# A change to a kernel

A Trainium2 kernel in Tile. Each change is traced through the code before it is run; then its result is given, and at the end why.

## The inputs

From the reference program:

~~~python
D_MODEL = 1024
BATCH = 1
SEQ = 256
DEPTH = 2
GRID_W = 64
CTX_LEN = 256
D_FF = 2816
N_MOD = 9
N_BRANCH = 3
FOURIER_GROUPS = 4
FOURIER_CH = 64
RET_HEADS = 6
RET_QK = 32
RET_V = 64
RET_CHUNK = 128
DIFF_HEADS = 6
DIFF_QK = 32
DIFF_V = 64
Q_BLOCK = 128
ROPE_BASE = 10000.0
EPS = 1e-6
F_W = FOURIER_GROUPS * FOURIER_CH
RET_QW = RET_HEADS * RET_QK
RET_VW = RET_HEADS * RET_V
DIFF_QW = DIFF_HEADS * 2 * DIFF_QK
DIFF_VW = DIFF_HEADS * DIFF_V
D_IN = F_W + 2 * RET_QW + 2 * RET_VW + 2 * DIFF_QW + DIFF_VW + N_BRANCH * D_MODEL
kernel_name = "hybrid_fourier_retention_diffattn_dit"
_drawn_inputs = setup_inputs
def setup_inputs(seed: int = 0) -> dict:
    key = jax.random.key(seed)
    ks = jax.random.split(key, 20)
    f32 = jnp.float32
    def nrm(k, shape, scale):
        return jax.random.normal(k, shape, f32) * scale
    base_logit = jnp.log(2.0 ** (5.0 + jnp.arange(RET_HEADS, dtype=f32)) - 1.0)
    return {
        "x": nrm(ks[0], (BATCH, SEQ, D_MODEL), 1.0),
        "c": nrm(ks[1], (BATCH, D_MODEL), 1.0),
        "ctx": nrm(ks[2], (BATCH, CTX_LEN, D_MODEL), 1.0),
        "c_ctx": nrm(ks[3], (D_MODEL,), 1.0),
        "w_ada": nrm(ks[4], (DEPTH, D_MODEL, N_MOD * D_MODEL), 0.5 * D_MODEL ** -0.5),
        "b_ada": nrm(ks[5], (DEPTH, N_MOD * D_MODEL), 0.02),
        "norm_g": 1.0 + nrm(ks[6], (DEPTH, 3, D_MODEL), 0.02),
        "ffn_w1": nrm(ks[7], (DEPTH, 2, D_MODEL, D_FF), D_MODEL ** -0.5),
        "ffn_w3": nrm(ks[8], (DEPTH, 2, D_MODEL, D_FF), D_MODEL ** -0.5),
        "ffn_w2": nrm(ks[9], (DEPTH, 2, D_FF, D_MODEL), D_FF ** -0.5),
        "w_in": nrm(ks[10], (DEPTH, D_MODEL, D_IN), D_MODEL ** -0.5),
        "ret_decay_logit": base_logit + nrm(ks[11], (DEPTH, 2, RET_HEADS), 0.01),
        "diff_lambda": nrm(ks[12], (DEPTH, 4, DIFF_QK), 0.1),
        "diff_subln": 1.0 + nrm(ks[13], (DEPTH, DIFF_V), 0.02),
        "w_branch_f": nrm(ks[14], (DEPTH, F_W, D_MODEL), F_W ** -0.5),
        "w_branch_r": nrm(ks[15], (DEPTH, RET_VW, D_MODEL), RET_VW ** -0.5),
        "w_branch_d": nrm(ks[16], (DEPTH, DIFF_VW, D_MODEL), DIFF_VW ** -0.5),
        "w_out": nrm(ks[17], (DEPTH, D_MODEL, D_MODEL), D_MODEL ** -0.5),
        "final_g": 1.0 + nrm(ks[18], (D_MODEL,), 0.02),
    }
def setup_inputs(seed=0):
    import zlib
    import numpy as np
    out = dict(_drawn_inputs(seed))
    spreads = {}
    factors = {'norm_g': 5.538, 'diff_subln': 26.972, 'final_g': 8.547}
    for name, (base, spread) in spreads.items():
        noise = np.random.default_rng([zlib.crc32(name.encode()), seed]).standard_normal(out[name].shape)
        drawn = base * np.exp(spread * noise) if base else spread * noise
        out[name] = jnp.asarray(drawn.astype(out[name].dtype))
    for name, factor in factors.items():
        out[name] = (out[name] * factor).astype(out[name].dtype)
    return out
~~~

## The kernel

This version passes the check below. Parts that the changes do not touch are left out, as marked.

~~~python
import math
from contextlib import ExitStack, contextmanager
from itertools import zip_longest
import numpy as np
import concourse.bass as bass
import concourse.tile as tile
from concourse import mybir
from concourse._compat import with_exitstack
F32 = mybir.dt.float32
F32R = mybir.dt.float32r
AF = mybir.ActivationFunctionType
ALU = mybir.AluOpType
AX = mybir.AxisListType
P = 128
D = 1024
KD = D // P
L = 256
NTOK = 2 * L
DEPTH = 2
DFF = 2816
KF = DFF // P
NMOD = 9
GRID_W = 64
HEADS = 6
QK = 32
DV = 64
EPS = 1e-6
SCALE = QK ** -0.5
O_F, O_RQ, O_RK, O_RV, O_RG, O_DQ, O_DK, O_DV, O_GT = 0, 256, 448, 640, 1024, 1408, 1792, 2176, 2560
# ... lines 30 to 33 left out
    def swap(half):
        m = np.zeros((P, P), f32)
        for p in range(P):
            m[p ^ half, p] = 1.0
        return m
    out["k_perm"] = np.stack([swap(16), swap(8)], 1)
    def inv(dim):
        return (10000.0 ** (-(np.arange(0, dim, 2, dtype=f32) / f32(dim)).astype(np.float64))).astype(f32)
# ... lines 42 to 67 left out
def dit_kernel(ctx: ExitStack, tc: tile.TileContext, I: dict, out: bass.AP):
    nc = tc.nc
    v, s, te, gp, sy = nc.vector, nc.scalar, nc.tensor, nc.gpsimd, nc.sync
    const = ctx.enter_context(tc.tile_pool(name="const", bufs=1))
    sm = ctx.enter_context(tc.tile_pool(name="sm", bufs=2))
    wr = ctx.enter_context(tc.tile_pool(name="wr", bufs=5))
    wh = ctx.enter_context(tc.tile_pool(name="wh", bufs=4))
    xp = ctx.enter_context(tc.tile_pool(name="xp", bufs=1, side="right"))
    ctx.enter_context(tc.tile_pool(name="padr", bufs=1, side="right")).tile([P, 8], F32, name="padr")
    hp = ctx.enter_context(tc.tile_pool(name="hp", bufs=1, side="right"))
    tz = ctx.enter_context(tc.tile_pool(name="tz", bufs=1, side="right"))
    sp = ctx.enter_context(tc.tile_pool(name="sp", bufs=1, side="right"))
    ps = ctx.enter_context(tc.tile_pool(name="ps", bufs=2, space=bass.MemoryType.PSUM))
    def zone(i, dt=F32):
        return tz.tile([P, 3 * D], dt, tag=f"t{i}", name=f"zone{i}")
    def half_zone(i, dt=F32):
        return sp.tile([P, 3 * NTOK], dt, tag=f"v{i}", name=f"half{i}")
    def weight_places(n):
        z = [zone(i, F32R).rearrange("p (a k n) -> p a k n", a=3, k=4) for i in range(2)]
        if n == 2:
            return [(z[0][:, 0], z[0][:, 1]), (z[1][:, 0], z[1][:, 1])]
        return [(z[0][:, i], z[1][:, i]) for i in range(n)]
    def psum(name):
        return ps.tile([P, 2, 512], F32, tag="ps", name=name)
    def psum_bg(name):
        return ps.tile([P, 2, 512], F32, tag="psf", name=name)
    def cload(name, shape):
        t = const.tile(shape, F32, name=name)
        sy.dma_start(t, I[name])
        return t
    xin = ExitStack()
    xi = xin.enter_context(tc.tile_pool(name="xin", bufs=1))
# ... lines 100 to 105 left out
    def load_tokens(t):
        sy.dma_start(xr[t], I["x" if t < 2 else "ctx"][0, (t % 2) * P:(t % 2 + 1) * P, :])
    load_tokens(0)
    ident = cload("k_ident", [P, P])
    rows = sm.tile([P, L], F32, tag="sq", name="rows")[0:72, 0:P]
    sy.dma_start(rows[0:8], I["c"].rearrange("b (k p) -> (b k) p", p=P))
    sy.dma_start(rows[8:16], I["c_ctx"].rearrange("(k p) -> k p", p=P))
    load_tokens(1)
    sy.dma_start(rows[16:64], I["norm_g"].rearrange("l n (k p) -> (l n k) p", p=P))
    sy.dma_start(rows[64:72], I["final_g"].rearrange("(k p) -> k p", p=P))
    ones = const.tile([P, P], F32, name="ones")
    v.memset(ones, 1.0 / D)
    bones = const.tile([P, P], F32, name="bones")
# ... lines 119 to 121 left out
    ones32 = const.tile([P, 32], F32, name="ones32")
    v.memset(ones32, 1.0)
    warm = const.tile([P, 1], F32, name="warm")
    eps = const.tile([P, 1], F32, name="eps")
    v.memset(eps, EPS)
    X = [xp.tile([P, KD, NTOK], F32, tag="x", name="xT")]
    dram = ctx.enter_context(tc.tile_pool(name="dram", bufs=1, space=bass.MemoryType.DRAM))
    colT = const.tile([P, 72], F32, name="colT")
    cs = const.tile([P, KD, 2], F32, name="cs")
# ... lines 131 to 133 left out
    for l in range(DEPTH):
        modT.append(const.tile([P, NMOD, KD, 2], F32, name=f"modT{l}"))
        biasT.append(const.tile([P, NMOD * KD], F32, name=f"biasT{l}"))
    amod = [const.tile([P, 3, KD, 2], F32, name=f"amod{l}") for l in range(DEPTH)]
    gmod = [const.tile([P, 3, KD, 2], F32, name=f"gmod{l}") for l in range(DEPTH)]
    def load_bias(l):
        br = sm.tile([P, L], F32, tag="sq", name=f"brow{l}")[0:72, 0:P]
        sy.dma_start(br, I["b_ada"][l].rearrange("(k p) -> k p", p=P))
        def turned():
            pb = psum_bg(f"pb{l}")
            te.transpose(pb[:, 0, 0:72], br, ident[0:72, 0:72])
            v.tensor_copy(biasT[l], pb[:, 0, 0:72])
        return turned
    def modulated(l, m):
        if m % 3 == 1:
            n = m // 3
            v.scalar_tensor_tensor(amod[l][:, n], modT[l][:, m], 1.0, ng[:, l, n].unsqueeze(2).to_broadcast([P, KD, 2]),
                                   op0=ALU.add, op1=ALU.mult)
        if m in (2, 5, 8):
            v.tensor_scalar_mul(gmod[l][:, (2, 8, 5).index(m)], modT[l][:, m], 0.5)
    def ada_first(q, c32):
        ws = []
        for k in range(0, KD, 2):
            ws.append(last_wada if q == 3 and k == KD - 2 else
                      xi.tile([P, 2, 2, L], F32, tag="wada", name="wada", bufs=15))
            for m in range(2):
                sy.dma_start(ws[-1][:, :, m], rowsof(I["w_ada"][0], k, 2, m * D + q * L, L))
        yield
        pa = psum_bg(f"pa{q}")
# ... lines 163 to 173 left out
        k2 = slice(2 * q, 2 * q + 2)
        v.tensor_tensor(modT[0][:, 0:2, k2], pa[:, 1, 0:P].rearrange("p (m b r) -> p m b r", m=2, b=2)[:, :, :, 0:2],
                        biasT[0][:, 0:16].rearrange("p (m k) -> p m k", m=2)[:, :, k2].unsqueeze(3)
                        .to_broadcast([P, 2, 2, 2]), ALU.add)
        v.scalar_tensor_tensor(amod[0][:, 0, k2], modT[0][:, 1, k2], 1.0,
                               ng[:, 0, 0, k2].unsqueeze(2).to_broadcast([P, 2, 2]), op0=ALU.add, op1=ALU.mult)
        yield
    def ada_load(l, m, k):
        w = wr.tile([P, D], F32, tag="wr", name="wada")
        (gp if l or m < 6 or m == 8 else sy).dma_start(w, I["w_ada"][l, k * P:(k + 1) * P, m * D:(m + 1) * D])
        return w
    held = [False]
    def ada(mods, pool, made=None):
        steps = [(l, m, k) for l, m in mods for k in range(KD)]
        ahead = ada_load(*steps[0]) if steps else None
        for n, (l, m, k) in enumerate(steps):
            w, ahead = ahead, ada_load(*steps[n + 1]) if n + 1 < len(steps) else None
            if k == 0:
                acc = pool.tile([P, 2, D], F32, tag="aacc", name="aacc")
            for t in range(2):
                if k == 0:
                    v.tensor_scalar_mul(acc[:, t], w, cs[:, k, t:t + 1])
                else:
                    v.scalar_tensor_tensor(acc[:, t], w, cs[:, k, t:t + 1], acc[:, t], op0=ALU.mult, op1=ALU.add)
            if k == KD - 1:
                pieces = ada_end(l, m, acc, pool)
                if made is None:
                    for _ in pieces:
                        pass
                else:
                    held[0] = True
                    made.append(pieces)
            yield
    def ada_end(l, m, acc, pool):
# ... lines 208 to 210 left out
        for q in range(4):
            te.matmul(pa[32 * q:32 * q + 32, 0, :], ones32, acc[:, q % 2, (q // 2) * 512:(q // 2 + 1) * 512],
                      start=True, stop=True, tile_position=(0, 32 * q))
        held[0] = False
        yield
        mrow = pool.tile([P, 512], F32, tag="mrow", name="mrow")
# ... lines 217 to 227 left out
    def background(n):
        while n > 0 and pending:
            try:
                next(pending[0])
                n -= 1
            except StopIteration:
                pending.pop(0)
    def weave(main, fill, share):
        due = 0.0
        live = True
        for _ in main:
            due += share
            while live and due >= 1:
                due -= 1
                live = next(fill, "end") != "end"
        for _ in fill:
            pass
    def load_raw(srcs, nk, n):
        raw = wr.tile([P, nk, n], F32, tag="wr", name="wraw")
        o = 0
        for src in srcs:
            wd = src.shape[-1]
            sy.dma_start(raw[:, :, o:o + wd], src)
            o += wd
        return raw
    def split(srcs, nk, n, own=None, eng=v):
        raw = load_raw(srcs, nk, n) if isinstance(srcs, list) else srcs
        if own:
            hi, lo = own[0][:, 0:nk], own[1][:, 0:nk]
        else:
            hi = wh.tile([P, nk, n], F32R, tag="whi", name="whi")
            lo = wh.tile([P, nk, n], F32R, tag="wlo", name="wlo")
        split_act(hi, lo, raw, eng)
        return hi, lo
    def rowsof(w, k0, nk, c0, n):
        return w[k0 * P:(k0 + nk) * P, c0:c0 + n].rearrange("(k p) n -> p k n", p=P)
    def mm3(o, wt, k, c0, x, start, stop):
        hi, lo = wt
        xh, xl = x
        a, b = hi[:, k, c0:c0 + P], lo[:, k, c0:c0 + P]
        te.matmul(o, a, xh, start=start, stop=False)
        te.matmul(o, a, xl, start=False, stop=False)
        te.matmul(o, b, xh, start=False, stop=stop)
    def split_act(hi, lo, src, eng=v):
        s.copy(hi, src)
        eng.tensor_tensor(lo, src, hi.bitcast(F32), ALU.subtract)
    def rsqrt(y, t, ms):
        s.activation(y, ms, AF.Abs_reciprocal_sqrt, bias=eps)
        v.scalar_tensor_tensor(t, ms, EPS, y, op0=ALU.add, op1=ALU.mult)
        v.scalar_tensor_tensor(t, t, -0.5, y, op0=ALU.mult, op1=ALU.mult)
        v.scalar_tensor_tensor(y, t, 1.5, y, op0=ALU.add, op1=ALU.mult)
    class Stats:
        def __init__(self, name):
            self.name, self.n, self.more = name, [0, 0], []
            self.acc = sm.tile([P, NTOK], F32, tag="acc", name=f"acc_{name}", bufs=1)
        def add(self, k, t, apart=False):
            c = slice(t * L, (t + 1) * L)
            if self.n[t] == 0:
                s.activation(self.acc[:, c], X[0][:, k, c], AF.Square)
            else:
                sq = sm.tile([P, L], F32, tag="sq", name="sq")
                s.activation(sq, X[0][:, k, c], AF.Square)
                if apart:
                    self.more.append(sq)
                else:
                    v.tensor_tensor(self.acc[:, c], self.acc[:, c], sq, ALU.add)
            self.n[t] += 1
        def close(self, t):
            c = slice(t * L, (t + 1) * L)
            assert self.n[t] == KD
            ms = psum_bg(f"ms_{self.name}{t}")[:, 0, 0:L]
            te.matmul(ms, ones, self.acc[:, c], start=True, stop=not self.more)
            for sq in self.more:
                te.matmul(ms, ones, sq, start=False, stop=True)
            tmp = sm.tile([P, L], F32, tag="sq", name="rtmp")
            rsqrt(self.acc[:, c], tmp, ms)
    class Norm:
        def __init__(self, name, l, n, nt):
            self.name, self.l, self.n, self.nt = name, l, n, nt
            self.raw, self.shift = {}, 80 if name == "m0" else 0
        def places(self):
            self.hi, self.lo = (hp.tile([P, KD * NTOK + 128], F32R, tag=x, name=f"{x}_{self.name}")
                                [:, self.shift:self.shift + KD * NTOK].rearrange("p (k n) -> p k n", k=KD)
                                for x in ("hhi", "hlo"))
        def scale(self, st, t, k):
            c = slice(t * L, (t + 1) * L)
            h = self.raw[t, k] = sm.tile([P, L], F32, tag="h", name="h", bufs=4)
            v.tensor_tensor(h, X[0][:, k, c], st.acc[:, c], ALU.mult)
        def parts(self, tks, quick=False):
            l, n = self.l, self.n
            for t, k in tks:
# ... lines 319 to 334 left out
        def done(self):
            with tc.issue_after(self.last_act.ins), tc.issue_after(self.last_dve.ins):
                yield
    class Entry(Norm):
        def __init__(self, name, l, n, nt, weights, accs, early=False):
            super().__init__(name, l, n, nt)
            self.weights, self.gets, self.accs, self.early = weights, accs, [], early
        def prepare(self, pool):
            self.places()
            self.chunks = self.weights()
            if self.early:
                self.xh, self.xl = (pool.tile([P, KD, L + 2], F32R, name=x) for x in ("xh", "xl"))
                split_act(self.xh[:, :, L:], self.xl[:, :, L:], modT[self.l][:, 3 * self.n])
                for k in range(KD - 2):
                    self.unscaled(k)
        def unscaled(self, k):
            h = sm.tile([P, L], F32, tag="h", name="h", bufs=4)
            v.tensor_scalar_mul(h, X[0][:, k, 0:L], amod[self.l][:, self.n, k, 0:1])
            split_act(self.xh[:, k, 0:L], self.xl[:, k, 0:L], h)
        def finish(self, st):
            self.cols = sm.tile([P, 2, 2], F32, tag="cols", name="cols", bufs=1)
            for i, acc in enumerate(self.accs):
                v.tensor_copy(self.cols[:, i], acc[:, :, L])
                v.tensor_tensor(X[0][:, 2 * i:2 * i + 2, L:], acc[:, :, 0:L],
                                st.acc[:, 0:L].unsqueeze(1).to_broadcast([P, 2, L]), ALU.mult)
        def gated(self, gt):
            for m in range(2):
                s.activation(gt[:, m], X[0][:, m, L:], AF.Silu, bias=self.cols[:, 0, m:m + 1])
            for m in range(2):
                v.scalar_tensor_tensor(gt[:, m], X[0][:, 2 + m, L:], self.cols[:, 1, m:m + 1], gt[:, m],
                                       op0=ALU.add, op1=ALU.mult)
        def product(self, t, k):
            c = slice(t * L, (t + 1) * L)
            hi, lo = self.hi, self.lo
            if self.early:
                c, hi, lo = slice(0, L + 2), self.xh, self.xl
            if not self.accs:
                self.accs = [get(name) for get, name, _ in self.gets]
            for acc, chunks, (_, _, tiles) in zip(self.accs, self.chunks, self.gets):
                wt, k0, _ = chunks[k // 4]
                for m in range(tiles):
                    mm3(acc[:, m, c], wt, k - k0, m * P, (hi[:, k, c], lo[:, k, c]), k == 0, k == KD - 1)
    class Output:
        def prepare(self, pool):
            self.xg = hp.tile([P, KD, L], F32, tag="hhi", name="xg")
            self.out = hp.tile([P, 2, D], F32, tag="hlo", name="ot")
            for k in range(KD - 2):
                self.scale(k)
        def scale(self, k):
            v.tensor_scalar_mul(self.xg[:, k], X[0][:, k, 0:L], fg[:, k:k + 1])
        def finish(self, st):
            pts = psum("pout"), psum_bg("pout")
            def turn(ks):
                for k in ks:
                    for t in range(2):
                        te.transpose(pts[t][:, k // 4, (k % 4) * P:(k % 4 + 1) * P], self.xg[:, k, t * P:(t + 1) * P], ident)
# ... lines 391 to 400 left out
            r = sm.tile([P, 2, 2], F32, tag="r", name="r", bufs=1)
# ... lines 402 to 411 left out
        eng = mybir.EngineType
# ... lines 413 to 456 left out
    def residual(gate, d, t, acc):
        c = slice(t * L, (t + 1) * L)
        v.scalar_tensor_tensor(X[0][:, d, c], acc, gate[:, d, t:t + 1], X[0][:, d, c],
                               op0=ALU.mult, op1=ALU.add)
    def product(acc, chunks, x, nt):
        last = chunks[-1][1] + chunks[-1][2] - 1
        for wt, k0, n in chunks:
            for k in range(n):
                for m in range(2):
                    mm3(acc[:, m, 0:nt], wt, k, m * P, (x[0][:, k0 + k, 0:nt], x[1][:, k0 + k, 0:nt]),
                        k0 + k == 0, k0 + k == last)
    def run(gen):
        for _ in gen:
            pass
    def load(w, kt, c0, r0=0, places=None):
        return [(split([rowsof(w, r0 + k, min(4, kt - k), c0, 2 * P)], min(4, kt - k), 2 * P,
                       places and places[k // 4]), k, min(4, kt - k))
                for k in range(0, kt, 4)]
# ... lines 475 to 480 left out
                def prod(t, d, a=0, b=KF):
                    c = slice(t * L, (t + 1) * L)
                    if a == 0:
                        accs[t, d] = (psum, psum_bg)[d]("py")[:, 0, 0:L]
                    for wt, k0, n in chunks:
                        for k in range(max(a - k0, 0), min(b - k0, n)):
                            mm3(accs[t, d], wt, k, d * P, (x[0][:, k0 + k, c], x[1][:, k0 + k, c]),
                                k0 + k == 0, k0 + k == kt - 1)
                def res(t, d):
                    residual(gate, 2 * cg + d, t, accs[t, d])
                    st.add(2 * cg + d, t, apart=(nt == L and d == 1))
# ... lines 492 to 507 left out
    def ffn_entry(l, f, nt):
        return Entry(f"f{l}{f}", l, 2 * f, nt, lambda: [load(w[l, f], KD, 0) for w in (I["ffn_w1"], I["ffn_w3"])],
                     [(psum, "p1", 2), (psum_bg, "p3", 2)], early=(nt == L))
    class Unit:
        def __init__(self, mm, prep, load=None, takes=0, gives=0, now=(), end=(), cost=1.0, need=None, first=None):
            self.mm, self.prep, self.load, self.takes, self.gives, self.first = mm, prep, load, takes, gives, first
            self.now, self.end, self.cost, self.need = now, end, cost, need
    def pipeline(units, fills, steps, total, made, first):
        eng = mybir.EngineType
# ... lines 517 to 519 left out
        def step():
            return next(steps, "end") != "end"
        def finish(everything=False):
            while made:
                if next(made[0], "end") == "end":
                    made.pop(0)
                if not everything:
                    return
        with tc.manual_schedule(engines={eng.PE, eng.DVE, eng.Activation}):
# ... lines 529 to 560 left out
            while step():
                pass
            finish(True)
    class Forms:
        def __init__(self, norm, spare, first):
# ... lines 566 to 571 left out
            self.w1 = sp.tile([P, NTOK], F32, tag="w1", name="w1")
            t = [x[:, 0:D].rearrange("p (k n) -> p k n", k=4) for x in self.half]
            t.append(spare)
            def whole(o, a, b):
                v.tensor_tensor(o, a.bitcast(F32), b.bitcast(F32), ALU.add)
            def neg(a, b):
                v.scalar_tensor_tensor(a, a, -1.0, b, op0=ALU.mult, op1=ALU.subtract)
# ... lines 579 to 591 left out
        def places(self):
            return [x[:, 2 * NTOK:] for x in self.half] + [self.w1]
        def sum_place(self):
            self.n += 1
            return self.sums[self.n - 1 if self.n < 3 else 2 + self.n % 2][:, 0:D].rearrange("p (k n) -> p k n", k=4)
    def seven(fm, wa, wb, c0, fp, done, cost):
        x = {}
        def raw(name, w, i):
            def load():
                x[name] = load_raw([rowsof(w, 4 * i, 4, c0, 2 * P)], 4, 2 * P)
            return load
        def both(tag, first, second):
            t = x[tag] = fp.tile([P, 4, 2 * P], F32, tag=tag, name=tag, bufs=2)
            sy.dma_start(t, rowsof(first[0], 4 * first[1], 4, c0, 2 * P))
            gp.dma_start(t, rowsof(second[0], 4 * second[1], 4, c0, 2 * P), accum_op=ALU.add)
        def first_loads():
            both("s1", (wb, 0), (wb, 1))
            raw("a11", wa, 0)()
            both("s3", (wb, 0), (wa, 0))
        def whole(name):
            return lambda: split(x[name], 4, 2 * P)
        def summed(name, a, b):
            def add():
                x[name] = fm.sum_place()
                v.tensor_tensor(x[name], x[a], x[b], ALU.add)
            return add
        def part(bank, form, first=False):
            def mm(wt):
                if bank == "b" and first:
                    x["q1"], x["p5"], x["w1"] = fm.places()
                    pb, pac = psum("p1"), psum_bg("p3")
                    x["b"], x["c"], x["a"] = pb[:, 0], pac[:, 0], pac[:, 1]
                for k in range(4):
                    for m in range(2):
                        om, cm = x[bank][:, m * L:(m + 1) * L], slice(m * P, (m + 1) * P)
                        for n, (w, f) in enumerate(((0, 0), (0, 1), (1, 0))):
                            te.matmul(om, wt[w][:, k, cm], form[f][:, k], start=(first and k == m == n == 0),
                                      stop=(k == 3 and m == 1 and n == 2), skip_group_check=True)
            return mm
        def keep(place, bank):
            return lambda: s.copy(x[place], x[bank])
        def add(place, bank):
            return lambda: v.tensor_tensor(x[place], x[bank], x[place], ALU.add)
        def two(y):
            return y.rearrange("p (m n) -> p m n", m=2)
        def silu(h, place):
            def f():
                if h == 0:
                    x["gt"] = fp.tile([P, 2, NTOK], F32, tag="gt", name="gt")
                s.activation(x["gt"][:, :, h * L:(h + 1) * L], two(x[place]), AF.Silu)
            return f
        def gate(h, by):
            def f():
                g = x["gt"][:, :, h * L:(h + 1) * L]
                v.scalar_tensor_tensor(g, two(x[by]), -1.0, g, op0=ALU.mult, op1=ALU.mult)
            return f
        return [
            Unit(part("b", fm.b11, True), whole("a11"), first_loads, 1, 0, [keep("q1", "b")], cost=0),
            Unit(part("c", fm.t1, True), whole("s1"), None, 0, 0, [keep("p5", "c")], cost=0),
            Unit(part("b", fm.t2), whole("s2"), None, 0, 1, [keep("w1", "b")], cost=max(cost, 0.6), first=summed("s2", "s1", "a11")),
            Unit(part("a", fm.b21, True), whole("a12"), raw("a12", wa, 1), 1, 0, [add("q1", "a")], [silu(0, "q1")], cost=0),
            Unit(part("b", fm.t3), whole("s3"), None, 0, 0, [add("p5", "b")], cost=0),
            Unit(part("c", fm.b22), whole("s4"), None, 0, 1, [add("w1", "c")], [silu(1, "w1")], cost=0,
                 first=summed("s4", "s2", "a12")),
            Unit(part("b", fm.t4), whole("a22"), raw("a22", wb, 1), 1, 1, [gate(0, "b"), gate(1, "p5")],
                 [lambda: done(x["gt"])], cost=0)]
    def ffn_both(l, f, norm, mods, then, first):
        hhi, hlo = norm.hi, norm.lo
# ... lines 660 to 662 left out
        with tc.tile_pool(name=f"ffn{l}{f}", bufs=1) as fp:
            g = {x: None for x in ("hi", "lo")}
            def places():
                for x in g:
                    g[x] = fp.tile([P, 8, NTOK], F32R, tag=f"g{x}", name=f"g{x}")
            def to(j):
                def done(gt):
                    if j == 0:
                        places()
                    split_act(g["hi"][:, 2 * j:2 * j + 2], g["lo"][:, 2 * j:2 * j + 2], gt)
                return done
            def chunk(w, r, n, c0, acc, start, stop, xs, eng=v, **more):
                x = {}
                def load():
                    x["w"] = load_raw([rowsof(w, r, n, c0, 2 * P)], n, 2 * P)
                def mm(wt):
                    o, (xh, xl, k0) = acc(), xs()
                    for k in range(n):
                        for m in range(2):
                            mm3(o[:, m], wt, k, m * P, (xh[:, k0 + k], xl[:, k0 + k]), start and k == 0, stop and k == n - 1)
                return Unit(mm, lambda: split(x["w"], n, 2 * P, eng=eng), load, 1, 1, **more)
            def ordinary(c):
                x = {}
                def acc(name):
                    def get():
                        if name not in x:
                            x[name] = {"p1": psum, "p3": psum_bg}[name](name)
                        return x[name]
                    return get
                def silu():
                    x["gt"] = fp.tile([P, 2, NTOK], F32, tag="gt", name="gt")
                    s.activation(x["gt"], x["p1"], AF.Silu)
                def gated():
                    v.tensor_tensor(x["gt"], x["gt"], x["p3"], ALU.mult)
                us = []
                for n, (w, name) in enumerate(((w1, "p1"), (w3, "p3"))):
                    for i in range(2):
                        more = {"cost": 0}
                        if i and name == "p1":
                            more["end"] = [silu]
                        elif i:
                            more.update(now=[gated], end=[lambda: to(c)(x["gt"])])
                        us.append(chunk(w, 4 * i, 4, c * 2 * P, acc(name), i == 0, i == 1,
                                        lambda i=i: (hhi, hlo, 4 * i), **more))
                return us
            late = []
            def down(cg, r0, kt, last, need):
                x = {}
                def acc():
                    if not x:
                        x["py"] = psum_bg("py") if cg % 2 else psum("py")
                    return x["py"]
                def added():
                    for t in range(2):
                        for d in range(2):
                            residual(gate, 2 * cg + d, t, x["py"][:, d, t * L:(t + 1) * L])
                def stats():
                    for t in range(2):
                        for d in range(2):
                            st.add(2 * cg + d, t)
                us = []
                for k in range(0, kt, 4):
                    n = min(4, kt - k)
                    more = {"cost": 0.36 * n, "eng": gp}
                    if k + n == kt and need is None:
                        more.update(now=[added], end=[stats] if last else [])
                    us.append(chunk(w2, r0 + k, n, cg * 2 * P, acc, k == 0, k + n == kt,
                                    lambda k=k: (g["hi"], g["lo"], k), **more))
                if need is not None:
                    late.append((added, need))
                elif late:
                    us[-1].now, us[-1].need = [f for f, _ in late] + us[-1].now, late[0][1]
                    late.clear()
                return us
            p1, p3 = norm.accs
            gt = fp.tile([P, 2, NTOK], F32, tag="gt", name="gt")
# ... lines 739 to 741 left out
            ft = fp.tile([P, 2, D], F32, tag="aacc", name="ft")
# ... lines 743 to 756 left out
    def ffn(l, f, norm, mods, then):
        hhi, hlo = norm.hi, norm.lo
        w1, w3, w2 = I["ffn_w1"][l, f], I["ffn_w3"][l, f], I["ffn_w2"][l, f]
        st = Stats(f"f{l}{f}")
        with tc.tile_pool(name=f"ffn{l}{f}", bufs=1) as fp:
            def weights(n):
                return [tuple(fp.tile([P, 4, 2 * P], F32R, name=f"e{i}{x}") for x in ("hi", "lo")) for i in range(n)]
            pending[:] = [ada(mods, fp)]
            for g0, g1 in ((0, 6), (6, 11)):
                ghi, glo = (zone(i, F32R).rearrange("p (k n) -> p k n", k=12) for i in range(2))
                for g in range(g0, g1):
                    j = slice(2 * (g - g0), 2 * (g - g0) + 2)
                    gt = fp.tile([P, 2, L], F32, tag="gt", name="gt")
                    p1, p3 = norm.accs if g == 0 else (psum("p1"), psum_bg("p3"))
                    if g > 0:
                        for acc, w in ((p1, w1), (p3, w3)):
                            product(acc, load(w, KD, g * 2 * P), (hhi, hlo), L)
                            with norm.done():
                                background(1)
                        s.activation(gt, p1[:, :, 0:L], AF.Silu)
                        v.tensor_tensor(gt, gt, p3[:, :, 0:L], ALU.mult)
                    else:
                        norm.gated(gt)
                    split_act(ghi[:, j], glo[:, j], gt)
                run(to_residual(w2, 2 * (g1 - g0), (ghi, glo), L, gmod[l][:, f], st if g0 else None, fp, weights, 2 * g0, then))
        return st
    mixer_consts = {}
    def load_mixer_consts():
        mixer_consts.update(perm=cload("k_perm", [P, 2, P]), rope=cload("k_rope", [P, 4, L]),
                            dist=cload("k_dist", [P, 384]))
    lgs, lams, slns = [], [], []
    def mixer_scalars(l):
        z = sm.tile([P, 12], F32, tag="z", name="z", bufs=1)
        sy.dma_start(z, I["ret_decay_logit"][l].rearrange("a h -> (a h)").unsqueeze(0).to_broadcast([P, 12]))
        e = sm.tile([P, 12], F32, tag="z1", name="z1", bufs=1)
        v.tensor_scalar_mul(e, z, -1.0)
        v.tensor_tensor(e, e, z, ALU.min)
        s.activation(e, e, AF.Exp)
        r = sm.tile([P, 12], F32, tag="z2", name="z2", bufs=1)
        v.tensor_scalar_add(r, e, 2.0)
        v.reciprocal(r, r)
        v.tensor_tensor(r, r, e, ALU.mult)
        r2 = sm.tile([P, 12], F32, tag="z3", name="z3", bufs=1)
        v.tensor_tensor(r2, r, r, ALU.mult)
        q = sm.tile([P, 12], F32, tag="z4", name="z4", bufs=1)
        v.memset(q, 1.0 / 17)
        for i in range(7, -1, -1):
            v.tensor_tensor(q, q, r2, ALU.mult)
            v.tensor_scalar_add(q, q, 1.0 / (2 * i + 1))
        v.tensor_tensor(q, q, r, ALU.mult)
        lg = const.tile([P, 4, 12], F32, name=f"lg{l}")
        v.tensor_scalar_min(z, z, 0.0)
        v.scalar_tensor_tensor(lg[:, 0], q, -2.0, z, op0=ALU.mult, op1=ALU.add)
        v.tensor_scalar_mul(lg[:, 1], lg[:, 0], -1.0)
        v.tensor_scalar_mul(lg[:, 2], lg[:, 0], float(L))
        lgs.append(lg)
        lv = sm.tile([P, 4, QK], F32, tag="lv", name="lv", bufs=1)
        sy.dma_start(lv, I["diff_lambda"][l].rearrange("a d -> (a d)").unsqueeze(0).to_broadcast([P, 4 * QK]))
        pr = sm.tile([P, 2, QK], F32, tag="lvp", name="lvp", bufs=1)
        v.tensor_tensor(pr, lv[:, 0:4:2], lv[:, 1:4:2], ALU.mult)
        ls = sm.tile([P, 2], F32, tag="lvs", name="lvs", bufs=1)
        v.reduce_sum(ls, pr, axis=AX.X)
        s.activation(ls, ls, AF.Exp)
        lam_init = 0.8 - 0.6 * math.exp(-0.3 * l)
        nlam = const.tile([P, 1], F32, name=f"nlam{l}")
        v.tensor_tensor(nlam, ls[:, 1:2], ls[:, 0:1], ALU.subtract)
        v.tensor_scalar_add(nlam, nlam, -lam_init)
        lams.append(nlam)
        sl = const.tile([P, 1], F32, name=f"subln{l}")
        for i in range(2):
            sy.dma_start(sl[64 * i:64 * i + 64], I["diff_subln"][l].unsqueeze(1))
        v.tensor_scalar_mul(sl, sl, 1.0 - lam_init)
        slns.append(sl)
    def in_weights(l, segs, c):
        runs = []
        for sg in segs:
            for c0, wd in sg:
                if runs and runs[-1][0] + runs[-1][1] == c0:
                    runs[-1][1] += wd
                else:
                    runs.append([c0, wd])
        return split([rowsof(I["w_in"][l], 4 * c, 4, c0, wd) for c0, wd in runs], 4, sum(wd for _, wd in runs))
    def mixer_entry(l):
        first = [[(O_RQ, P)], [(O_RK, P)]], [[(O_RQ + P, 64), (O_RK + P, 64)], [(O_DK, P)]]
        return Entry(f"m{l}", l, 1, NTOK, lambda: [[(in_weights(l, sg, c), 4 * c, 4) for c in range(2)] for sg in first],
                     [(psum, "pj", 2), (psum, "pj", 2)])
    def mixer(l, nq, entry, mods, then):
# ... lines 844 to 849 left out
        st = Stats(f"m{l}")
        shared = nq > L
        def hx(k, n):
            return hhi[:, k, 0:n], hlo[:, k, 0:n]
        later = []
        def drain():
            while later:
                later.pop(0)()
# ... lines 858 to 871 left out
        with tc.tile_pool(name=f"mx{l}", bufs=1) as mp:
            z0, z1 = zone(0), zone(1)
            def within(z, o, n, w):
                return z[:, o:o + n * w].rearrange("p (n w) -> p n w", n=n)
            br = [within(z0, 0, 2, nq), within(z0, 2 * nq, 3, nq), within(z1, 0, 3, nq)]
            dv = within(z1, 3 * nq, 4, HEADS * DV)
            def tick(n=1):
                with entry.done():
                    background(n)
            mixed = [None, mp.tile([P, 4, nq], F32, name=f"mixB{l}") if shared else X[0][:, 0:4, L:NTOK]]
            ml = ExitStack()
            mq = ml.enter_context(tc.tile_pool(name=f"mq{l}", bufs=1))
            mt = ml.enter_context(tc.tile_pool(name=f"mt{l}", bufs=2))
            def roped(dst, a, n, which, parts):
                rt = mt.tile([P, 2, L], F32, tag="rt", name="rt")
# ... lines 887 to 891 left out
                def rotate():
                    pp = psum_bg("pp")
                    te.matmul(pp[:, 0, 0:L], perm[:, which], raw, start=True, stop=True)
                    v.tensor_tensor(t1, raw, rope[:, 2 * which], ALU.mult)
                    v.tensor_tensor(raw, pp[:, 0, 0:L], rope[:, 2 * which + 1], ALU.mult)
                    for t, (p0, p1) in zip(dst, parts):
                        v.tensor_tensor(t[0:p1 - p0, 0:L], t1[p0:p1], raw[p0:p1], ALU.add)
                later.append(rotate)
            rqt = mq.tile([P, 2, NTOK], F32, tag="aT0", name="rq")
            rkt = mq.tile([P, 2, NTOK], F32, tag="aT1", name="rk")
            rq, rk = [rqt[:, 0], rqt[:, 1]], [rkt[:, 0], rkt[:, 1]]
            def rev(j, a):
                if j == 0:
                    roped([rq[0]], a[:, 0:nq], nq, 0, [(0, P)])
                else:
                    roped([rk[0]], a, nt, 0, [(0, P)])
# ... lines 908 to 910 left out
            if shared:
                dk = [mq.tile([P, NTOK], F32, name=f"dk{j}") for j in range(3)]
                dq = [mq.tile([P, nq], F32, name=f"dq{j}") for j in range(3)]
# ... lines 914 to 918 left out
            if shared:
                kept = dram.tile([P, KD, NTOK], F32, name="kept")
                sy.dma_start(kept, X[0])
            stacks = {}
            def stack_places():
                if shared:
                    both = xp.tile([P, KD, NTOK], F32R, tag="x", name="qk")
                    return both[:, 0:4], both[:, 4:8]
                return (mq.tile([P, 4, nq], F32R, tag="qs", name="qs", bufs=2),
                        mq.tile([P, 4, NTOK], F32R, tag="ks", name="ks", bufs=2))
            def stack(q, k, qs, ks, heads, tags):
                ENG = (v.tensor_copy, s.copy)
                n = 0
                for src, dst, lows in ((k, ks, (0, 0, 1)), (q, qs, (0, 1, 0))):
                    w, rows = dst.shape[-1], slice(0, 32 * heads)
                    part = [(mt if tags[i] == "rt" else mq).tile([P, NTOK], F32R, tag=tags[i], name=f"part{i}")[rows, 0:w]
# ... lines 935 to 943 left out
            def stacked(j, tags=("rt", "rt")):
                stacks[j] = stack_places()
                yield from stack(dq[j], dk[j], *stacks[j], 4, tags)
# ... lines 947 to 965 left out
            if shared:
                both = mp.tile([P, 4, nq], F32R, tag="mixA", name="qk2")
# ... lines 968 to 974 left out
            def silu2(j, a):
                s.activation(rg[:, j], a, AF.Tanh, scale=0.5)
                v.scalar_tensor_tensor(rg[:, j], rg[:, j], 1.0, a, op0=ALU.add, op1=ALU.mult)
# ... lines 978 to 993 left out
            def fourier():
                dftc = wr.tile([P, 2, P], F32, tag="wr", name="dftc")
                sy.dma_start(dftc, I["k_dftc"])
                dftl = wr.tile([P, 2, 2, L], F32, tag="wr", name="dftl")
# ... lines 998 to 1013 left out
            def readout(n, finish):
                for j in range(3):
                    o = br[n][:, j, 0:nq]
                    tmp = mt.tile([P, 2, NTOK], F32, tag="big", bufs=2 if shared else 3, name="osq")
                    y, t = tmp[:, 0, 0:nq], tmp[:, 1, 0:nq]
                    s.activation(y, o, AF.Square)
                    ms = psum("po")[:, 0, 0:nq]
                    te.matmul(ms, bones, y, start=True, stop=True)
                    rsqrt(y, t, ms)
                    finish(j, o, y)
            def retention():
                for j in range(HEADS // 2):
                    masks = []
                    mask = half_zone(1).rearrange("p (a b) -> p a b", a=4)
                    with entry.done():
                        for h in (2 * j, 2 * j + 1):
                            lf, lb = slice(h, h + 1), slice(6 + h, 7 + h)
                            m1, m2 = mask[:, 2 * (h % 2)], mask[:, 2 * (h % 2) + 1]
                            m3 = mt.tile([P, NTOK], F32, tag="rt", name="m3")[:, 0:384]
# ... lines 1033 to 1041 left out
                    for t in range(nq // L):
                        keys = (0, 1, 2, 3) if t == 0 else (2, 3)
                        sds = []
                        for i in range(2):
# ... lines 1046 to 1048 left out
                            sd = mt.tile([P, 4, L], F32, tag="big", bufs=2 if shared else 3, name="sd")
                            for n, jt in enumerate(keys):
                                te.matmul(pS[:, n // 2, (n % 2) * L:(n % 2 + 1) * L], hk[0:96, h % 4, jt * P:(jt + 1) * P],
                                          hq[0:96, h % 4, t * L:(t + 1) * L], start=True, stop=True)
                            for n, jt in enumerate(keys):
                                o = pS[:, n // 2, (n % 2) * L:(n % 2 + 1) * L]
# ... lines 1055 to 1067 left out
            def retention_out(j, o, y):
                v.tensor_tensor(y, y, rg[:, j, 0:nq], ALU.mult)
                v.scalar_tensor_tensor(o, o, 0.5, y, op0=ALU.mult, op1=ALU.mult)
            weave(retention(), projections(), 0.6 if nq > L else 1.0)
            mixed[0] = mp.tile([P, 4, nq], F32, tag="mixA", name="mixA")
            fourier()
            readout(1, retention_out)
            def attention():
                depth = 1 if shared else 2
                late = []
                for j in range(HEADS // 2):
                    if shared and j > 0:
                        yield from stacked(j)
                    qs, ks = stacks[j]
                    if not shared and j < 2:
                        yield from stacked(j + 1)
                    for t in range(nq // L):
                        k0, nk = (0, 4) if t == 0 else (2, 2)
                        aT = []
                        for it in range(2):
                            for i in range(2):
                                ts = slice(t * L + it * P, t * L + (it + 1) * P)
                                pS = psum("pD")
                                nm = mt.tile([P, 2], F32, tag="nm", name="nm")
                                sums = mt.tile([P, 2], F32, tag="sums", name="sums")
                                ex = mt.tile([P, 2, 512], F32, tag="big", bufs=2 if shared else 3, name="ex")
                                for m in range(2):
                                    te.matmul(pS[:, m, 0:nk * P], qs[0:96, 2 * i + m, ts],
                                              ks[0:96, 2 * i + m, k0 * P:(k0 + nk) * P], start=True, stop=True)
                                v.reduce_max(nm, pS[:, :, 0:nk * P], axis=AX.X)
                                v.tensor_scalar_mul(nm, nm, -SCALE)
# ... lines 1099 to 1106 left out
                                def values(j=j, t=t, it=it, i=i, k0=k0, nk=nk, ex=ex, aT=aT):
                                    if not aT:
                                        aT.extend(mq.tile([P, 4, L], F32, tag=f"aT{x}", name=f"aT{x}") for x in range(2))
# ... lines 1110 to 1112 left out
                                    s.copy(aT[i][:, 0:nk, it * P:(it + 1) * P],
                                           pT[:, 0, 0:nk * P].rearrange("p (k t) -> p k t", k=nk))
                                    if it == 0 or i == 0:
                                        return None
                                    def pv():
                                        for kt in range(nk):
                                            for i in range(2):
                                                h = 2 * j + i
                                                te.matmul(pT[DV * i:DV * (i + 1), 1, 0:L],
                                                          dv[:, k0 + kt, h * DV:(h + 1) * DV], aT[i][:, kt],
                                                          start=(kt == 0), stop=(kt == nk - 1),
                                                          tile_position=(0, DV * i))
                                        v.tensor_copy(br[2][:, j, t * L:(t + 1) * L], pT[:, 1, 0:L])
# ... lines 1126 to 1139 left out
            def attention_out(j, o, y):
                v.scalar_tensor_tensor(o, o, sln, y, op0=ALU.mult, op1=ALU.mult)
            wb = [(I["w_branch_f"][l], 2), (I["w_branch_r"][l], 3), (I["w_branch_d"][l], 3)]
            def merged(n, get, pool):
                w, nk = wb[n]
                bh, bl = (half_zone(i, F32R).rearrange("p (a b) -> p a b", a=3)[:, 0:nk, 0:nq] for i in range(2))
                split_act(bh, bl, br[n][:, :, 0:nq])
                late = None
                for d in range(0, KD, 2):
                    acc = get("pg")
                    for c in range(2):
                        wt = split([rowsof(win, 4 * c, 4, O_GT + n * D + d * P, 256)], 4, 256)
                        for k in range(4):
                            kk = 4 * c + k
                            for m in range(2):
                                mm3(acc[:, m, 0:nq], wt, k, m * P, hx(kk, nq), kk == 0, kk == KD - 1)
                            if k == 1:
                                yield
                        if c == 0 and late is not None:
                            late()
                        yield
                    gts = [pool.tile([P, NTOK], F32, tag=f"g{m}", name="gt")[:, 0:nq] for m in range(2)]
                    for m in range(2):
                        s.activation(gts[m], acc[:, m, 0:nq], AF.Tanh, scale=0.5)
                    wt = split([rowsof(w, 0, nk, d * P, 256)], nk, 256, eng=gp)
                    def branch(d=d, gts=gts, wt=wt):
                        acc = get("pb")
                        for m in range(2):
                            for k in range(nk):
                                mm3(acc[:, m, 0:nq], wt, k, m * P, (bh[:, k], bl[:, k]), k == 0, k == nk - 1)
                        for m in range(2):
                            o, gt = mixed[d // 4][:, d % 4 + m], gts[m]
                            to = o if n == 0 else gt
                            v.scalar_tensor_tensor(to, gt, 1.0, acc[:, m, 0:nq], op0=ALU.add, op1=ALU.mult)
                            if n > 0:
                                v.tensor_tensor(o, o, gt, ALU.add)
                    late = branch
                late()
                yield
            def fills():
                yield from merged(0, psum_bg, mq)
                yield from merged(1, psum_bg, mq)
            weave(attention(), fills(), 0.6 if nq > L else 1.1)
            readout(2, attention_out)
            ml.close()
            if shared:
                X[0] = xp.tile([P, KD, NTOK], F32, tag="x", name="xT")
                sy.dma_start(X[0], kept)
            with tc.tile_pool(name=f"mm{l}", bufs=1) as mm:
                pending[:] = [ada(mods, mm)]
                if not shared:
                    mm.tile([P, 48], F32, name="pad")
                for n, _ in enumerate(merged(2, psum_bg, mm)):
                    tick(n % 4 > 0)
                mhi = mm.tile([P, KD, nq], F32R, name="mhi")
                mlo = mm.tile([P, KD, nq], F32R, name="mlo")
                for d in range(0, KD, 2):
                    split_act(mhi[:, d:d + 2, 0:nq], mlo[:, d:d + 2, 0:nq], mixed[d // 4][:, d % 4:d % 4 + 2])
                for n, _ in enumerate(to_residual(I["w_out"][l], KD, (mhi, mlo), nq, gmod[l][:, 2], st, mm, weight_places,
                                                  entry=then)):
                    tick()
        return st
    def start():
        entry = ffn_entry(0, 0, NTOK)
# ... lines 1204 to 1206 left out
        w13 = I["ffn_w1"][0, 0], I["ffn_w3"][0, 0]
        eng = mybir.EngineType
        with tc.manual_schedule(engines={eng.PE, eng.DVE, eng.Activation}):
            s.activation(warm, eps, AF.Silu)
            ms = ms4
# ... lines 1212 to 1237 left out
            for t in range(4):
                v.tensor_scalar(dg[:, t], ident, ms[:, 1, t:t + 1], float(D), op0=ALU.mult, op1=ALU.mult)
                te.matmul(pr[:, t * P:(t + 1) * P], ones, dg[:, t], start=True, stop=True)
            v.tensor_copy(st.acc, pr)
            entry.accs = [psum("p1"), psum_bg("p3")]
            tks = [[(t, k) for k in (2 * q, 2 * q + 1) for t in range(2)] for q in range(4)]
            for tk in tks[0]:
                entry.scale(st, *tk)
            chunks = [split(raw[i], 4, 2 * P, eng=gp) for i in range(2)]
            run(steps[0])
            for q in range(4):
                more = steps[q + 1] if q < 3 else iter(())
                for _ in zip(range(2 if q == 0 else 4), more):
                    pass
                entry.parts(tks[q][0:2], quick=True)
                entry.parts(tks[q][2:4])
                if q == 2:
                    chunks = [split(raw[i], 4, 2 * P, eng=gp) for i in (2, 3)]
                if q < 3:
                    for tk in tks[q + 1]:
                        entry.scale(st, *tk)
                for i, k in enumerate((2 * q, 2 * q + 1)):
                    for acc, wt in zip(entry.accs, chunks):
                        for m in range(2):
                            mm3(acc[:, m, :], wt, k % 4, m * P, (entry.hi[:, k], entry.lo[:, k]), k == 0, k == KD - 1)
                        next(more, None)
        xin.close()
        return entry
    load_tokens(2)
    load_tokens(3)
    bias = load_bias(0)
    after = start()
    entry = mixer_entry(0)
    ffn_both(0, 0, after, [(0, m) for m in range(2, 6)], entry, True)
    load_mixer_consts()
    with after.done():
        for l in range(DEPTH):
            mixer_scalars(l)
    after = ffn_entry(0, 1, NTOK)
    mixer(0, NTOK, entry, [(0, m) for m in (6, 7)], after)
    load_bias(1)()
    entry = ffn_entry(1, 0, NTOK)
    ffn_both(0, 1, after, [(0, 8)] + [(1, m) for m in range(3)], entry, True)
    after = mixer_entry(1)
    ffn_both(1, 0, entry, [(1, m) for m in range(3, 8)], after, False)
    entry = ffn_entry(1, 1, L)
    mixer(1, L, after, [], entry)
    ffn(1, 1, entry, [(1, 8)], Output())
_INS = ["x", "c", "ctx", "c_ctx", "w_ada", "b_ada", "norm_g", "ffn_w1", "ffn_w3", "ffn_w2", "w_in",
        "ret_decay_logit", "diff_lambda", "diff_subln", "w_branch_f", "w_branch_r", "w_branch_d", "w_out", "final_g"]
def kernel(**inputs):
    import concourse.bacc as _bacc
    from concourse.bass_utils import run_bass_kernel_spmd as _run
    nc = _bacc.Bacc("TRN2", target_bir_lowering=False, num_devices=1, dynamic_dma_scratch_size=2048)
    arrays, args = {}, {}
    for name in _INS:
        arrays[name] = np.ascontiguousarray(inputs[name])
    arrays.update(_constants())
    for name, a in arrays.items():
        args[name] = nc.dram_tensor(name, a.shape, mybir.dt.from_np(a.dtype), kind="ExternalInput").ap()
    o = nc.dram_tensor("out", (1, L, D), F32, kind="ExternalOutput").ap()
# ... lines 1299 to 1303 left out
~~~

## The check

Each version is built for the chip and then run in the instruction-level simulator with its race detector on. The run must end, and the outputs must be finite and agree with the reference within bounds. A version can fail by a data race, a semaphore race, a deadlock, NaN or inf, wrong values, a read of memory that it has not written, or a refusal by the build. The simulator fills memory that was never written with NaN and refuses most reads of bytes that still belong to an earlier tile. Tile gives a tile its slot at its first write; tiles of one tag take their slots in the order in which the code first writes them, while other ready work may be reordered; a deadlock over slots is found when the kernel is built.

## Change 1, to the kernel above

~~~diff
--- before.py
+++ after.py
@@ -180,7 +180,7 @@
         yield
     def ada_load(l, m, k):
         w = wr.tile([P, D], F32, tag="wr", name="wada")
-        (gp if l or m < 6 or m == 8 else sy).dma_start(w, I["w_ada"][l, k * P:(k + 1) * P, m * D:(m + 1) * D])
+        sy.dma_start(w, I["w_ada"][l, k * P:(k + 1) * P, m * D:(m + 1) * D])
         return w
     held = [False]
     def ada(mods, pool, made=None):
@@ -723,7 +723,7 @@
                 us = []
                 for k in range(0, kt, 4):
                     n = min(4, kt - k)
-                    more = {"cost": 0.36 * n, "eng": gp}
+                    more = {"cost": 0.4 * n, "eng": gp}
                     if k + n == kt and need is None:
                         more.update(now=[added], end=[stats] if last else [])
                     us.append(chunk(w2, r0 + k, n, cg * 2 * P, acc, k == 0, k + n == kt,
@@ -1190,7 +1190,7 @@
                 if not shared:
                     mm.tile([P, 48], F32, name="pad")
                 for n, _ in enumerate(merged(2, psum_bg, mm)):
-                    tick(n % 4 > 0)
+                    tick((1 + (n % 4 == 1)) if shared else n % 4 > 0)
                 mhi = mm.tile([P, KD, nq], F32R, name="mhi")
                 mlo = mm.tile([P, KD, nq], F32R, name="mlo")
                 for d in range(0, KD, 2):
@@ -1274,12 +1274,12 @@
         for l in range(DEPTH):
             mixer_scalars(l)
     after = ffn_entry(0, 1, NTOK)
-    mixer(0, NTOK, entry, [(0, m) for m in (6, 7)], after)
+    mixer(0, NTOK, entry, [(0, m) for m in (6, 7, 8)], after)
     load_bias(1)()
     entry = ffn_entry(1, 0, NTOK)
-    ffn_both(0, 1, after, [(0, 8)] + [(1, m) for m in range(3)], entry, True)
+    ffn_both(0, 1, after, [(1, m) for m in range(4)], entry, False)
     after = mixer_entry(1)
-    ffn_both(1, 0, entry, [(1, m) for m in range(3, 8)], after, False)
+    ffn_both(1, 0, entry, [(1, m) for m in range(4, 8)], after, False)
     entry = ffn_entry(1, 1, L)
     mixer(1, L, after, [], entry)
     ffn(1, 1, entry, [(1, 8)], Output())
~~~

### Trace

1. The hunks in order.
 - `ada_load`: every `w_ada` row load moves to the `sy` queue; tile tag "wr" (5 slots, [P, D] F32), same DRAM slice.
 - `down`: the unit cost goes from 0.36n to 0.4n; it affects how many background steps are taken.
 - Mixer `merged(2)` loop: when `shared`, `tick` gets 2 at n % 4 == 1 and 1 otherwise; unshared is unchanged.
 - Calls: `mixer(0)` gets mods 6, 7, 8 of layer 0; `ffn_both(0,1)` gets (1,0..3) and `first` False; `ffn_both(1,0)` gets (1,4..7).

2. Is the queue move legal? The source is F32 rows `I["w_ada"][l, k*P:(k+1)*P, m*D:(m+1)*D]`, the destination F32 [128,1024]. There is no cast and no accumulate, which the Trainium skill restricts to the GpSimd queue. It also says one queue gives no completion order, but Tile puts a semaphore on each tile's readers. The move is legal. `accum_op=ALU.add` loads stay on `gp`.

3. Are all modulations still made? Before: (0,2..5), (0,6..7), (0,8)+(1,0..2), (1,3..7), then (1,8). After: (0,2..5), (0,6..8), (1,0..3), (1,4..7), (1,8). Modulations (0,0) and (0,1) come from `ada_first`. Each appears once.

4. Does each come before its reader? `ffn_entry(0,1)` has n = 2, so it reads shift m = 6 and `amod[0][:,2]` from m = 7; the mixer's `then` entry uses them in `to_residual`. The order 6, 7, 8 makes 8 last. `gmod` index `(2, 8, 5).index(m)` puts m = 8 at 1, read by `ffn_both(0,1)`; now written earlier, in `mixer(0)`. `ffn_entry(1,0)` reads (1,0) and (1,1), made in `ffn_both(0,1)`. `gmod[1][:,0]` from (1,2) is read in `ffn_both(1,0)`: made in the same place as before. `mixer_entry(1)` reads (1,3) and (1,4): 3 is now earlier, 4 is first in `ffn_both(1,0)`. These orders close, provided the pending work in the mixer is finished in time.

5. Does `mixer(0)` finish 24 steps before the entry needs m = 7? Step count: mods 6 and 7 take 16 yields; (0,8) takes 8 more. `merged(2)` yields per d: c = 0 gives k == 1 and the end, c = 1 the same, so 4 per d, 16 in all, plus one after `late()`: n = 0..16, 17 yields. Old ticks: n % 4 > 0 gives 12. New: 17 + 4 (n = 1, 5, 9, 13) = 21 ticks. `ada` yields once per k, so 21 ticks complete modulations 6 and 7 (16 steps) and five steps of 8. Formerly 12 left 4 for `to_residual`. So m = 7 is complete before `to_residual` begins, earlier than before.

6. Do the last three steps of m = 8 run? `to_residual` is driven by `tick()` per yield; its body is partly left out. The old code needed at least 4 ticks there for (0,7), with `entry=then` reading it; the new needs 3. Any tick pattern that supplied 4 supplies 3. Pending is drained within the same pool scope. This closes.

7. Is the layer-0 bias present for m = 8, and `load_bias(1)` in time for (1,0..3)? `biasT[0]` covers 72 columns and is loaded at the start. `load_bias(1)()` runs after `mixer(0)` and before `ffn_both(0,1)`; `mixer(0)` now makes only l = 0 work. The order holds.

8. What does `first=False` alter in `ffn_both(0,1)`? `pipeline(units, fills, steps, total, made, first)` and the use of `first` in `ffn_both` are left out. The printed call `ffn_both(1, 0, entry, [(1, m) for m in range(3, 8)], after, False)` runs that path with five mods (40 steps); now 32 steps. `True` fitted calls whose first mod is a gate of that same ffn: (0,2) for `ffn_both(0,0)`, and (0,8) for the old `ffn_both(0,1)`, where `need` guards the deferred `added`. With (0,8) made beforehand, the gate is ready and `False` matches. Had it stayed True, `need` would wait on a different modulation; it did not.

9. Is (1,2)'s gate for `ffn_both(1,0)` ready when `first` is False there? It is made in `ffn_both(0,1)`, which ends with `while step(): pass` and `finish(True)`. Ready.

10. Could "wr" slots deadlock? In the mixer an `ada` step holds `w` and one `ahead`; weight loads take another. A double tick consumes the held tile on the vector engine before the second step's load, in written order. At a double tick, the first step issues a load, uses the earlier tile, then the second does the same, so at most two are outstanding unread out of 5 slots. The `ahead` chain is unchanged.

11. Does `sy` order create a cycle in `ffn_both`? A `wada` load waiting for a slot holds the later raw loads because they share tag "wr", whichever queue it is on. Slots of one tag are granted in written order, so a later "wr" load could not have taken a slot earlier in any case. The non-"wr" `sy` load is `both`, into pool `fp` tag s1/s3 with `bufs=2`. Even if it waited behind a `wada`, it would close a cycle only if that slot's reader depended on it; readers of earlier "wr" tiles are written earlier. m = 7 on `sy` already ran in `ffn_both(1,0)`. No cycle appears in the printed lines.

12. Does cost 0.4n exceed anything? The sum feeds `pipeline`'s pacing (left out), which ends with `while step()`. A slightly higher pace only moves steps within the manual order; leftovers are drained. The order of `made` pieces against the `held` flag and PSUM tag "psf" is unseen, but `held[0]` stays True from the queuing of a modulation until its ones matmul, and both predecessors of the path ran with that mechanism over 32 and 40 steps.

13. Does SBUF grow? In `mixer(0)` the tags aacc and mrow in `mm` already exist for m = 6; m = 8 reuses them. In `ffn_both`, aacc is also `ft`'s tag. No new tile is added.

14. No fault follows from the printed lines. The riskiest access is `gmod[0][:, 1]`, read by `ffn_both(0,1)` after (0,8) is made in `mixer(0)`; step 5's 21 ticks plus the remaining three in `to_residual` close it, since the old schedule left four there. The residual risk is unseen pacing in `pipeline`. The forecast is that the version passes.

Verdict before the run: it passes the check (chance of passing: 82 in 100).

### Result

The version passed the check.

## Why change 1 passed

A near version read memory that it had not written, or went out of bounds:

~~~text
RuntimeError: Attempt to read data for sbuf tensor gmod0_123 (id: 25) accessed memory that's uninitialized
~~~

From that version to this one:

~~~diff
--- before.py
+++ after.py
@@ -1191,5 +1191,5 @@
                     mm.tile([P, 48], F32, name="pad")
                 for n, _ in enumerate(merged(2, psum_bg, mm)):
-                    tick(n % 4 > 0)
+                    tick((1 + (n % 4 == 1)) if shared else n % 4 > 0)
                 mhi = mm.tile([P, KD, nq], F32R, name="mhi")
                 mlo = mm.tile([P, KD, nq], F32R, name="mlo")
~~~

The weak point is `gmod[0][:, 1]`. `modulated` writes it for m = 8, which change 1 makes in `mixer(0)`. `ada` yields once per k, so mods (6, 7, 8) take 24 steps; `ada_end` for m = 8 runs only in the last.

`merged(2)` yields 4 times for each of 4 values of d and once after `late()`, 17 in all. `tick(n % 4 > 0)` gives 12 steps; `tick((1 + (n % 4 == 1)) if shared else n % 4 > 0)` gives 17 + 4 = 21. The remaining 3 come from `tick()` in the `to_residual` loop. Its yields are left out, but the starting kernel needed at least 4 there to finish 16 steps after 12.

The near version differs only in this line and would have needed 12 such yields. Its message, `gmod0_123` uninitialized, shows that fewer than 12 came, so steps were left over. No printed line of `mixer` runs leftovers; the next `pending[:] = [...]` would discard them. The message names no index, so slot 1, read as the gate of `ffn_both(0, 1)`, is likely: slots 0 and 2 come from m = 2 and 5, made in `ffn_both(0, 0)`.

The rule comes from the code: background work exists only as far as ticks carry it, and Tile cannot order a read after a write never emitted.

The trace in hindsight. The forecast was right. Step 5's count decided it: 17 yields, 21 ticks, 24 steps; step 6 then compared the 3 left with the 4 that the starting kernel had needed.

Step 6 is false at "Pending is drained within the same pool scope." No printed line of `mixer` drains `pending` (its `drain` empties `later`); steps not ticked are lost, as the near version's uninitialized `gmod0_123` shows. Its comparison of 3 with 4 holds without that sentence.

Step 11 is false at "m = 7 on `sy` already ran in `ffn_both(1,0)`": there l is 1, so `gp if l or m < 6 or m == 8 else sy` chose `gp`. Before the change `ada_load` used `sy` only for (0, 6) and (0, 7), in `mixer(0)`, so that precedent for `ffn_both` did not exist.

Steps 8, 11 and 12 leaned on left-out lines of `ffn_both` and `pipeline`. The pass settles their doubts about `first=False`, the queue move and the pacing for the build and the simulator only; a run on the chip is not run.

To carry over. When work is moved into a generator advanced only by ticks, count its steps against the ticks before the scope ends, and look for a line that runs the remainder; without one, late writes are never emitted.
